# A change to a kernel

A Trainium2 kernel in Tile. Each change is traced through the code before it is run; then its result is given, and at the end why.

## The inputs

From the reference program:

~~~python
D_MODEL = 2048
BATCH = 1
SEQ = 512
DEPTH = 1
CHUNK = 64
D_MIX = D_MODEL
D_LRU = D_MIX // 2
D_POOL = D_MIX - D_LRU
LRU_HEADS = 16
LRU_HEAD_DIM = D_LRU // LRU_HEADS
CONV_WIDTH = 4
LRU_C = 8.0
POOL_WINDOWS = (2, 4, 8, 16)
POOL_GROUPS = len(POOL_WINDOWS)
POOL_GROUP_DIM = D_POOL // POOL_GROUPS
D_FF = ((8 * D_MODEL + 3 * 256 - 1) // (3 * 256)) * 256
N_MOD = 6
EPS = 1e-6
kernel_name = "hybrid_rglru_pool_swiglu_adaln"
_drawn_inputs = setup_inputs
def setup_inputs(seed: int = 0) -> dict:
    key = jax.random.key(seed)
    ks = jax.random.split(key, 24)
    f32 = jnp.float32
    nrm = lambda k, shape, s: jax.random.normal(k, shape, f32) * s
    a0 = jax.random.uniform(ks[12], (DEPTH, D_LRU), f32, 0.9, 0.999)
    s0 = a0 ** (1.0 / LRU_C)
    lam = jnp.log(s0) - jnp.log1p(-s0)
    return {
        "x": nrm(ks[0], (BATCH, SEQ, D_MODEL), 1.0),
        "c": nrm(ks[1], (BATCH, D_MODEL), 1.0),
        "w_ada": nrm(ks[2], (DEPTH, D_MODEL, N_MOD * D_MODEL), 0.5 * D_MODEL ** -0.5),
        "b_ada": nrm(ks[3], (DEPTH, N_MOD * D_MODEL), 0.02),
        "g_norm_mix": 1.0 + nrm(ks[4], (DEPTH, D_MODEL), 0.05),
        "w_in": nrm(ks[5], (DEPTH, D_MODEL, 2 * D_LRU + D_POOL), D_MODEL ** -0.5),
        "w_conv": nrm(ks[6], (DEPTH, CONV_WIDTH, D_LRU), CONV_WIDTH ** -0.5),
        "b_conv": nrm(ks[7], (DEPTH, D_LRU), 0.02),
        "w_rg_a": nrm(ks[8], (DEPTH, LRU_HEADS, LRU_HEAD_DIM, LRU_HEAD_DIM), LRU_HEAD_DIM ** -0.5),
        "b_rg_a": nrm(ks[9], (DEPTH, D_LRU), 0.02),
        "w_rg_i": nrm(ks[10], (DEPTH, LRU_HEADS, LRU_HEAD_DIM, LRU_HEAD_DIM), LRU_HEAD_DIM ** -0.5),
        "b_rg_i": nrm(ks[11], (DEPTH, D_LRU), 0.02),
        "lru_lambda": lam,
        "w_pool": nrm(ks[13], (DEPTH, POOL_GROUPS, POOL_GROUP_DIM, POOL_GROUP_DIM), POOL_GROUP_DIM ** -0.5),
        "ls_pool": 1.0 + nrm(ks[14], (DEPTH, POOL_GROUPS, POOL_GROUP_DIM), 0.1),
        "w_out": nrm(ks[15], (DEPTH, D_MIX, D_MODEL), D_MIX ** -0.5),
        "g_norm_ffn": 1.0 + nrm(ks[16], (DEPTH, D_MODEL), 0.05),
        "w_ffn_gate": nrm(ks[17], (DEPTH, D_MODEL, D_FF), D_MODEL ** -0.5),
        "w_ffn_up": nrm(ks[18], (DEPTH, D_MODEL, D_FF), D_MODEL ** -0.5),
        "w_ffn_down": nrm(ks[19], (DEPTH, D_FF, D_MODEL), D_FF ** -0.5),
        "g_norm_final": 1.0 + nrm(ks[20], (D_MODEL,), 0.05),
    }
def setup_inputs(seed=0):
    import zlib
    import numpy as np
    out = dict(_drawn_inputs(seed))
    spreads = {}
    factors = {'g_norm_mix': 3.609,
     'b_conv': 4.122,
     'b_rg_a': 25.373,
     'b_rg_i': 8.0,
     'ls_pool': 2.951,
     'g_norm_ffn': 3.991}
    for name, (base, spread) in spreads.items():
        noise = np.random.default_rng([zlib.crc32(name.encode()), seed]).standard_normal(out[name].shape)
        drawn = base * np.exp(spread * noise) if base else spread * noise
        out[name] = __import__('jax').numpy.asarray(drawn.astype(out[name].dtype))
    for name, factor in factors.items():
        out[name] = (out[name] * factor).astype(out[name].dtype)
    return out
~~~

## The kernel

This version passes the check below. Parts that the changes do not touch are left out, as marked.

~~~python
import heapq
from contextlib import ExitStack
import concourse.bass as bass
import concourse.tile as tile
from concourse import mybir
from concourse._compat import with_exitstack
from concourse.masks import make_identity
F32 = mybir.dt.float32
F32R = mybir.dt.float32r
I32 = mybir.dt.int32
AF = mybir.ActivationFunctionType
ALU = mybir.AluOpType
P = 128
D = 2048
T = 512
NT = T // P
KD = D // P
NL = KD // 2
HD = 64
EPS = 1e-6
WINDOWS = (2, 4, 8, 16)
PADW = 16
GELU_C0 = 0.7978845608028654
GELU_C1 = GELU_C0 * 0.044715
ADA_CHUNKS = (1, 1, 2, 2, 2, 2, 2, 2, 2)
GROUP_ENDS = (2, 8, 16)
HELD = 6
NFF = 5632 // 512
DOWN_BLOCKS = (3, 3, 3, 2)
BUFS = {"blk": 66, "raw": 6, "araw": 4, "hi": 3, "lo": 3, "acc": 6, "mm": 2}
SPARE = {"blk": 6}
class Program:
    QUEUES = {"tensor": "PE", "vector": "DVE", "scalar": "ACT", "gpsimd": "POOL", "sync": "SP"}
    TABLES = {AF.Sqrt: "sqrt", AF.Sigmoid: "sigmoid", AF.Exp: "exp", AF.Silu: "silu", AF.Tanh: "tanh"}
    LATENCY = {"PE": 0.2, "ACT": 0.16, "DVE": 0.13, "POOL": 0.1, "SP": 0.05}
    TABLE_LOAD = 1.28
    DMA_ISSUE, DMA_START, DMA_LAND = 0.57, 1.2, 0.9
    DMA_BUILD = 1.0
    CLOCK_TICK, CLOCK_SHARE = 3.413, 0.375
    SLACK, SLACK_DMA, SLACK_SUM = 0.05, 2.2, 4.5
    LOAD = 1.05
    AHEAD = 40.0
    RAW_AHEAD = 50.0
    SPARE_AHEAD = 40.0
    SCAN = 8
    class Queue:
        def __init__(self, prog, name):
            self.prog, self.name = prog, name
        def __getattr__(self, method):
            def record(*args, **kw):
                self.prog.add(self.name, method, args, kw)
            return record
    def __init__(self, nc, bufs, spare):
        self.nc, self.bufs, self.spare = nc, bufs, spare
        self.ops, self.tags = [], {}
        for q in self.QUEUES:
            setattr(self, q, self.Queue(self, q))
    def tile(self, pool, shape, dt, tag, name):
        t = pool.tile(shape, dt, tag=tag, bufs=self.bufs[tag], name=name)
        self.tags[t.tensor.name] = tag
        return t
    @staticmethod
    def region(ap):
        if ap.space == bass.MemoryType.DRAM:
            return ap.tensor.name, 0, P, 0, 1 << 30
        f0 = ap.offset % ap.ap[0][0]
        f1 = f0 + sum(s * (n - 1) for s, n in ap.ap[1:]) + 1
        p0 = ap.start_partition()
        return ap.tensor.name, p0, p0 + ap.shape[0], f0, f1
    def add(self, queue, method, args, kw):
        after, lead = kw.pop("after", None), kw.pop("lead", None)
# ... lines 72 to 80 left out
        reads = [v for v in ins if on_chip(v) and v.space not in (bass.MemoryType.PSUM, bass.MemoryType.DRAM) and v.shape[-1] > 1]
# ... lines 82 to 103 left out
        src = kw.get("in0") if method == "tensor_scalar" else kw.get("in_") if method == "tensor_copy" else None
# ... lines 105 to 126 left out
        at = 0.0
# ... lines 128 to 142 left out
        before = [set(op["pred"]) for op in self.ops]
# ... lines 144 to 173 left out
    def schedule(self):
# ... lines 175 to 177 left out
        users, first, last = {}, {}, {}
# ... lines 179 to 203 left out
        def lane(op):
            return op["q"], "".join(sorted(tags[x[0]] for x in op["w"] if first.get(x[0]) == op["i"]))
# ... lines 206 to 222 left out
        def buffers(op, now):
            need, when = [x[0] for x in op["w"] if x[0] in tags and x[0] not in taken], 0.0
            for name in need:
                tag = tags[name]
                late = op["due"] - shift - now
                if not free[tag] or tag == "raw" and late > self.RAW_AHEAD and not wide:
                    return need, None
                if not fits(name, self.spare.get(tag, 0) if late > self.SPARE_AHEAD else 0):
                    return need, None
                when = max(when, min(free[tag]))
            return need, when
        def push(op):
            heapq.heappush(lanes.setdefault(lane(op), []), (op["due"], op["i"]))
# ... lines 236 to 238 left out
        while left:
# ... lines 240 to 298 left out
            for name in op["tiles"]:
                users[name] -= 1
                last_use[name] = max(last_use.get(name, 0.0), end + self.LATENCY[q])
                if not users[name]:
                    free[tags[name]].append(last_use[name])
            for j in op["succ"]:
                waiting[j] -= 1
                r = ops[j]["q"]
                ready[j] = max(ready[j], end + (0.0 if r == q == "PE" else self.LATENCY[q] + 0.1 * (r == "PE")))
                if not waiting[j]:
                    push(ops[j])
        self.start = start
        return sorted(range(len(ops)), key=lambda i: (start[i], i))
    def issue(self):
        for i in self.schedule():
            queue, method, args, kw = self.ops[i]["call"]
            getattr(getattr(self.nc, queue), method)(*args, **kw)
@with_exitstack
def hybrid_trunk(ctx: ExitStack, tc: tile.TileContext, a: dict, out: bass.AP):
    ctx.enter_context(tc.nc.allow_non_contiguous_dma(reason="parameter rows"))
    const = ctx.enter_context(tc.tile_pool(name="const", bufs=1))
    pool = ctx.enter_context(tc.tile_pool(name="pool", bufs=1))
    dram = ctx.enter_context(tc.tile_pool(name="dram", bufs=1, space=bass.MemoryType.DRAM))
    psum = ctx.enter_context(tc.tile_pool(name="psum", bufs=1, space=bass.MemoryType.PSUM))
    ctx.enter_context(tc.manual_schedule())
    nc = Program(tc.nc, BUFS, SPARE)
    ids = iter(range(1 << 20))
    ts, tt, stt = nc.vector.tensor_scalar, nc.vector.tensor_tensor, nc.vector.scalar_tensor_tensor
    def padded(dt=F32):
        return nc.tile(pool, [P, PADW + T], dt, "blk", f"b{next(ids)}")
    def blk(dt=F32):
        return padded(dt)[:, 0:T]
    def stage(tag, n0, n1, dt=F32):
        t = nc.tile(pool, [P, 1024], dt, tag, f"{tag}{next(ids)}")
        return t[:, 0:n0 * n1].rearrange("p (a b) -> p a b", a=n0)
    def mmps(tag="mm"):
        return nc.tile(psum, [P, 512], F32, tag, f"{tag}{next(ids)}")
    def small(n=NL, dt=F32):
        return const.tile([P, n], dt, name=f"s{next(ids)}")
    def load(src, n0, n1, tag="raw"):
        t = stage(tag, n0, n1)
        nc.sync.dma_start(out=t, in_=src)
        return t
    def split_into(src, hi, lo):
        nc.scalar.activation(out=hi, in_=src, func=AF.Copy)
        tt(out=lo, in0=src, in1=hi.bitcast(F32), op=ALU.subtract)
    def weights(src, n0, n1):
        raw = load(src, n0, n1)
        hi, lo = stage("hi", n0, n1, F32R), stage("lo", n0, n1, F32R)
        split_into(raw, hi, lo)
        return hi, lo
    def mm3(ps, l, r, start, stop):
        nc.tensor.matmul(ps, l[0], r[0], start=start, stop=False)
        nc.tensor.matmul(ps, l[0], r[1], start=False, stop=False)
        nc.tensor.matmul(ps, l[1], r[0], start=False, stop=stop)
    def split_new(src):
        hi, lo = blk(F32R), blk(F32R)
        split_into(src, hi, lo)
        return hi, lo
    ident = const.tile([P, P], F32, name="ident")
    make_identity(tc.nc, ident)
    ones = const.tile([P, P], F32, name="ones")
    nc.vector.memset(ones, 1.0)
    ones_r = const.tile([P, P], F32R, name="ones_r")
    nc.vector.tensor_copy(out=ones_r, in_=ones)
    tiny = small(1)
    nc.vector.memset(tiny, 1e-36)
    def rows_of(src):
        return src.rearrange("(r p) -> r p", p=P)
    rows_c = const.tile([16, P], F32, name="rows_c")
    nc.sync.dma_start(out=rows_c, in_=rows_of(a["c"][0]), lead=1)
    c_act = const.tile([P, KD], F32, name="c_act")
    tp = mmps()
    nc.tensor.transpose(out=tp[:, 0:16], in_=rows_c, identity=ident[0:16, 0:16])
    nc.scalar.activation(out=c_act, in_=tp[:, 0:16], func=AF.Silu)
    def param_columns(cols, rows, srcs, lead=None):
        r = 0
        for src in srcs:
            n = src.shape[0]
            nc.sync.dma_start(out=rows[r:r + n, :], in_=src, lead=lead)
            r += n
        tp = mmps()
        nc.tensor.transpose(out=tp[:, 0:r], in_=rows, identity=ident[0:r, 0:r])
        nc.vector.tensor_copy(out=cols, in_=tp[:, 0:r])
    def rstd_from(ss, n=1, after=None):
        v, h, r, q, out = (small(n) for _ in range(5))
        nc.vector.reduce_sum(out=v, in_=ss.rearrange("p (n q) -> p n q", n=n), axis=mybir.AxisListType.X)
        ts(out=v, in0=v, scalar1=1.0 / D, scalar2=EPS, op0=ALU.mult, op1=ALU.add)
        nc.scalar.activation(out=r, in_=v, func=AF.Sqrt, after=after)
        ts(out=h, in0=v, scalar1=-0.5, scalar2=None, op0=ALU.mult)
        nc.vector.reciprocal(out=r, in_=r)
        if n == 1:
            stt(out=q, in0=r, scalar=r, in1=h, op0=ALU.mult, op1=ALU.mult)
            stt(out=out, in0=q, scalar=1.5, in1=r, op0=ALU.add, op1=ALU.mult)
        else:
            tt(out=h, in0=h, in1=r, op=ALU.mult)
            tt(out=q, in0=h, in1=r, op=ALU.mult)
            stt(out=out, in0=q, scalar=1.5, in1=r, op0=ALU.add, op1=ALU.mult)
        return out
    x2 = a["x"][0]
    xs = [[None] * 4 for _ in range(NT)]
    ss1 = small(4 * NT)
    sqrt_ready = small(1)
    nc.scalar.activation(out=sqrt_ready, in_=tiny, func=AF.Sqrt, after=c_act)
    for q in range(4):
        for t in range(NT):
            xs[t][q] = blk()
            nc.sync.dma_start(out=xs[t][q], in_=x2[t * P:(t + 1) * P, q * 512:(q + 1) * 512], lead=(0, 2, 4, 6)[q])
            ss = ss1[:, 4 * t + q:4 * t + q + 1]
            nc.scalar.activation(out=blk(), in_=xs[t][q], func=AF.Square, accum_out=ss)
    rstd1 = rstd_from(ss1, NT, after=sqrt_ready)
    xt = []
    for k in range(KD):
        ps = mmps("acc")
        for t in range(NT):
# ... lines 414 to 418 left out
    def along_tokens(rstd):
        ps, diag, row = mmps(), blk(), blk()
        for t in range(NT):
            dg = diag[:, t * P:(t + 1) * P]
            ts(out=dg, in0=ident, scalar1=rstd[t], scalar2=None, op0=ALU.mult)
            nc.tensor.matmul(ps[:, t * P:(t + 1) * P], ones, dg, start=True, stop=True)
        nc.scalar.activation(out=row, in_=ps, func=AF.Copy)
        return row
    def shifted(k):
        full = xt[k]
        if k == 0:
            hi, lo, sc, bi = blk(F32R), blk(F32R), gs[0][:, 0:1], sh[0][:, 0:1]
            nc.scalar.activation(out=hi, in_=full, func=AF.Identity, scale=sc, bias=bi)
            ts(out=full, in0=full, scalar1=sc, scalar2=bi, op0=ALU.mult, op1=ALU.add)
            tt(out=lo, in0=full, in1=hi.bitcast(F32), op=ALU.subtract)
            return hi, lo
        nc.scalar.activation(out=full, in_=full, func=AF.Identity, scale=gs[0][:, k:k + 1], bias=sh[0][:, k:k + 1])
        return split_new(full)
    w_ada = a["w_ada"][0].rearrange("(ko p) (s n) -> p ko s n", p=P, s=6)
    cols_a = const.tile([P, 96], F32, name="cols_a")
    cols_b = const.tile([P, 72], F32, name="cols_b")
    sh = [const.tile([P, KD], F32, name=f"sh{i}") for i in range(2)]
    gs = [const.tile([P, KD], F32, name=f"gs{i}") for i in range(2)]
    def ada_fma(acc, w, k):
        col = c_act[:, k:k + 1]
        if k == 0:
            ts(out=acc, in0=w, scalar1=col, scalar2=None, op0=ALU.mult)
        else:
            stt(out=acc, in0=w, scalar=col, in1=acc, op0=ALU.mult, op1=ALU.add)
    def ada_columns(which, k0, nk):
        nc_ = nk * P
        acc = blk()[:, 0:2 * nc_]
        nko = 512 // nc_
        for ko in range(0, KD, nko):
            w = nc.tile(pool, [P, 1024], F32, "araw", f"araw{next(ids)}").rearrange("p (s a b) -> p s a b", s=2, a=nko)
            for i in range(2):
                nc.sync.dma_start(out=w[:, i], in_=w_ada[:, ko:ko + nko, 3 * which + i, k0 * P:k0 * P + nc_],
                                  lead=5 if which + k0 == 0 else None)
            for i in range(nko):
                ada_fma(acc.rearrange("p (s b) -> p s b", s=2), w[:, :, i, :], ko + i)
        ps = mmps()
        for j in range(2 * nk):
            nc.tensor.matmul(ps[:, j:j + 1], acc[:, j * P:(j + 1) * P], ones[:, 0:1], start=True, stop=True)
        b0 = which * 32 + k0
        g = gs[which][:, k0:k0 + nk]
        tt(out=g, in0=ps[:, nk:2 * nk], in1=cols_a[:, b0 + 16:b0 + 16 + nk], op=ALU.add)
        tt(out=sh[which][:, k0:k0 + nk], in0=ps[:, 0:nk], in1=cols_a[:, b0:b0 + nk], op=ALU.add)
        gn = 64 + 16 * which + k0
        stt(out=g, in0=g, scalar=1.0, in1=cols_a[:, gn:gn + nk], op0=ALU.add, op1=ALU.mult)
    def ada_rows(which, q):
        acc, bias = blk(), blk()
        col = (which * 3 + 2) * D + q * 512
        nc.sync.dma_start(out=bias, in_=a["b_ada"][:, col:col + 512].broadcast_to([P, 512]))
        for ko in range(0, KD, 2):
            w = load(w_ada[:, ko:ko + 2, 3 * which + 2, q * 512:(q + 1) * 512], 2, 512, "araw")
            for i in range(2):
                ada_fma(acc, w[:, i, :], ko + i)
        hi, lo = split_new(acc)
        ps = mmps()
        nc.tensor.matmul(ps, ones_r, hi, start=True, stop=False)
        nc.tensor.matmul(ps, ones_r, lo, start=False, stop=True)
        gt = blk()
        tt(out=gt, in0=ps, in1=bias, op=ALU.add)
        return gt
    w_in = a["w_in"][0].rearrange("(ko p) n -> p ko n", p=P)
    h = [None] * KD
    proj = {}
    held = {n: mmps("acc") for n in range(HELD)}
    def columns(w, k, j):
        return w[0][:, k, j * P:(j + 1) * P], w[1][:, k, j * P:(j + 1) * P]
    def held_job(k0, nk, n0, m):
        w = weights(w_in[:, k0:k0 + nk, n0 * P:(n0 + m) * P], nk, m * P)
        for k in range(nk):
            for j in range(m):
                mm3(held[n0 + j], columns(w, k, j), h[k0 + k], k0 + k == 0, k0 + k == KD - 1)
        if k0 + nk == KD:
            for n in range(n0, n0 + m):
                proj[n] = blk()
                nc.scalar.activation(out=proj[n], in_=held.pop(n), func=AF.Copy)
    def group_job(k0, nk, n0, m):
        w = weights(w_in[:, k0:k0 + nk, n0 * P:(n0 + m) * P], nk, m * P)
        for j in range(m):
            n = n0 + j
            ps = mmps("acc" if k0 + nk == KD else "mm")
            for k in range(nk):
                mm3(ps, columns(w, k, j), h[k0 + k], k == 0, k == nk - 1)
            if k0 == 0:
                if n < NL:
                    proj[n] = blk()
                else:
                    proj[n] = padded()
                    nc.gpsimd.memset(proj[n][:, 0:PADW], 0.0)
                nc.scalar.activation(out=proj[n][:, -T:], in_=ps, func=AF.Copy)
            elif k0 + nk < KD:
                dst, tmp = proj[n][:, -T:], blk()
                nc.scalar.activation(out=tmp, in_=ps, func=AF.Copy)
                tt(out=dst, in0=tmp, in1=dst, op=ALU.add)
            else:
                dst = proj[n][:, -T:]
                tt(out=dst, in0=ps, in1=dst, op=ALU.add)
    def project(n0, m):
        pss = [mmps("acc") for _ in range(m)]
        for k0 in range(0, KD, 4):
            w = weights(w_in[:, k0:k0 + 4, n0 * P:(n0 + m) * P], 4, m * P)
            for j, ps in enumerate(pss):
                for k in range(4):
                    mm3(ps, columns(w, k, j), h[k0 + k], k0 + k == 0, k0 + k == KD - 1)
        return pss
    yt = [None] * KD
    def softplus():
        lam = cols_b[:, 56:64]
        zc, kk, r, pl, y, sp, spn = (small() for _ in range(7))
        e2 = small(NL, I32)
        stt(out=zc, in0=lam, scalar=-1.0, in1=lam, op0=ALU.mult, op1=ALU.min)
        ts(out=zc, in0=zc, scalar1=-87.0, scalar2=None, op0=ALU.max)
        magic = 12582912.0
        ts(out=kk, in0=zc, scalar1=1.4426950408889634, scalar2=magic, op0=ALU.mult, op1=ALU.add)
        ts(out=kk, in0=kk, scalar1=-magic, scalar2=None, op0=ALU.add)
        stt(out=r, in0=kk, scalar=-0.693359375, in1=zc, op0=ALU.mult, op1=ALU.add)
        stt(out=r, in0=kk, scalar=2.12194440e-4, in1=r, op0=ALU.mult, op1=ALU.add)
        ts(out=pl, in0=r, scalar1=1.0 / 5040, scalar2=None, op0=ALU.mult)
        for cf in (1.0 / 720, 1.0 / 120, 1.0 / 24, 1.0 / 6, 0.5, 1.0):
            stt(out=pl, in0=pl, scalar=cf, in1=r, op0=ALU.add, op1=ALU.mult)
        ts(out=e2, in0=kk, scalar1=127.0, scalar2=8388608.0, op0=ALU.add, op1=ALU.mult)
        stt(out=y, in0=pl, scalar=1.0, in1=e2.bitcast(F32), op0=ALU.add, op1=ALU.mult)
        ts(out=r, in0=y, scalar1=2.0, scalar2=None, op0=ALU.add)
        nc.vector.reciprocal(out=r, in_=r)
        tt(out=y, in0=y, in1=r, op=ALU.mult)
        tt(out=r, in0=y, in1=y, op=ALU.mult)
        ts(out=pl, in0=r, scalar1=1.0 / 17, scalar2=None, op0=ALU.mult)
        for n in (15, 13, 11, 9, 7, 5, 3):
            stt(out=pl, in0=pl, scalar=1.0 / n, in1=r, op0=ALU.add, op1=ALU.mult)
        stt(out=pl, in0=pl, scalar=1.0, in1=y, op0=ALU.add, op1=ALU.mult)
        ts(out=zc, in0=lam, scalar1=-1.0, scalar2=0.0, op0=ALU.mult, op1=ALU.max)
        stt(out=sp, in0=pl, scalar=2.0, in1=zc, op0=ALU.mult, op1=ALU.add)
        ts(out=spn, in0=sp, scalar1=-8.0, scalar2=None, op0=ALU.mult)
        ts(out=sp, in0=sp, scalar1=4.0, scalar2=None, op0=ALU.mult)
        return sp, spn
    def gate_weights(name):
        raw = stage("raw", NL, P)
        nc.gpsimd.memset(raw, 0.0)
        src = a[name][0].rearrange("(r two) i j -> two i r j", two=2)
        nc.sync.dma_start(out=raw[0:HD, :, 0:HD], in_=src[0])
        nc.sync.dma_start(out=raw[HD:P, :, HD:P], in_=src[1])
        halves = []
        for i in range(2):
            hi, lo = (blk(F32R).rearrange("p (a b) -> p a b", a=4) for _ in range(2))
            split_into(raw[:, 4 * i:4 * i + 4, :], hi, lo)
            halves.append((hi, lo))
        return halves
    def lru_conv(j):
        xr = proj.pop(j)
        cv = blk()
        nc.scalar.activation(out=cv, in_=xr, func=AF.Identity, scale=cols_b[:, 24 + j:25 + j], bias=cols_b[:, 32 + j:33 + j])
        for s in (1, 2, 3):
            r = (3 - s) * 8 + j
            stt(out=cv[:, s:], in0=xr[:, 0:T - s], scalar=cols_b[:, r:r + 1], in1=cv[:, s:], op0=ALU.mult, op1=ALU.add)
        return cv, split_new(cv)
    def lru_gates(j, cv, parts):
        gates = []
        for g in range(2):
            ps = mmps("acc")
            wh, wl = bd[g][j // 4]
            mm3(ps, (wh[:, j % 4, :], wl[:, j % 4, :]), parts, True, True)
            gt = blk()
            nc.scalar.activation(out=gt, in_=ps, func=AF.Sigmoid, bias=cols_b[:, 40 + 8 * g + j:41 + 8 * g + j])
            gates.append(gt)
        tt(out=cv, in0=cv, in1=gates[1], op=ALU.mult)
        return gates[0], cv
    def lru_decay(j, r, cv):
        dec = blk()
        nc.scalar.activation(out=dec, in_=r, func=AF.Exp, scale=spn[:, j:j + 1])
        nc.scalar.activation(out=r, in_=r, func=AF.Tanh, scale=sp[:, j:j + 1])
        stt(out=cv, in0=dec, scalar=1.0, in1=cv, op0=ALU.add, op1=ALU.mult)
        return dec, r, cv
    def lru_scan(j, dec, u, cv):
        nc.scalar.activation(out=u, in_=u, func=AF.Sqrt, bias=tiny)
        tt(out=cv, in0=cv, in1=u, op=ALU.mult)
        nc.vector.tensor_tensor_scan(out=u, data0=dec, data1=cv, initial=0.0, op0=ALU.mult, op1=ALU.add)
        return u
    def gelu_in(ps):
        gr, t1 = blk(), blk()
        nc.scalar.activation(out=gr, in_=ps, func=AF.Copy, scale=0.5)
        nc.scalar.activation(out=t1, in_=ps, func=AF.Square)
        nc.gpsimd.tensor_scalar(out=t1, in0=t1, scalar1=2.0 * GELU_C1, scalar2=2.0 * GELU_C0, op0=ALU.mult, op1=ALU.add)
        nc.gpsimd.tensor_tensor(out=t1, in0=t1, in1=gr, op=ALU.mult)
        nc.scalar.activation(out=t1, in_=t1, func=AF.Tanh)
        return gr, t1
    def lru_out(j, hr, gr, t1):
        nc.gpsimd.tensor_tensor(out=gr, in0=gr, in1=hr, op=ALU.mult)
        stt(out=gr, in0=t1, scalar=1.0, in1=gr, op0=ALU.add, op1=ALU.mult)
        yt[j] = split_new(gr)
    w_pool = a["w_pool"][0]
    inv = const.tile([P, PADW], F32, name="inv")
    for i in range(PADW):
        nc.gpsimd.memset(inv[:, i:i + 1], 1.0 / (i + 1))
    def pool_group(g):
        w = WINDOWS[g]
        pooled = []
        for j in range(2):
            xp = proj.pop(16 + 2 * g + j)
            cur, sft = xp, 1
            while sft < w:
                nxt = padded()
                lo = 2 * sft - 1
                nc.gpsimd.tensor_tensor(out=nxt[:, lo:], in0=cur[:, lo:], in1=cur[:, lo - sft:PADW + T - sft], op=ALU.add)
                cur, sft = nxt, 2 * sft
            o = blk()
            stt(out=o, in0=cur[:, PADW:], scalar=1.0 / w, in1=xp[:, PADW:], op0=ALU.mult, op1=ALU.subtract)
            tt(out=o[:, 0:w - 1], in0=cur[:, PADW:PADW + w - 1], in1=inv[:, 0:w - 1], op=ALU.mult)
            tt(out=o[:, 0:w - 1], in0=o[:, 0:w - 1], in1=xp[:, PADW:PADW + w - 1], op=ALU.subtract)
            pooled.append(split_new(o))
        wt = weights(w_pool[g].rearrange("(ko p) n -> p ko n", p=P), 2, 256)
        for j in range(2):
            ps = mmps()
            for k in range(2):
                mm3(ps, columns(wt, k, j), pooled[k], k == 0, k == 1)
            col = cols_b[:, 64 + 2 * g + j:65 + 2 * g + j]
            hi, lo = blk(F32R), blk(F32R)
            nc.scalar.activation(out=hi, in_=ps, func=AF.Copy, scale=col)
            stt(out=lo, in0=ps, scalar=col, in1=hi.bitcast(F32), op0=ALU.mult, op1=ALU.subtract)
            yt[NL + 2 * g + j] = (hi, lo)
    b_ada = rows_of(a["b_ada"][0])
    param_columns(cols_a, const.tile([96, P], F32, name="rows_a"),
                  [b_ada[0:32, :], b_ada[48:80, :], rows_of(a["g_norm_mix"][0]), rows_of(a["g_norm_ffn"][0])],
                  lead=3)
    start = 0
    group = 0
    for ci, nk in enumerate(ADA_CHUNKS):
        ada_columns(0, start, nk)
        end = start + nk
        for k in range(start, end):
            h[k] = shifted(k)
        if end == 8:
            param_columns(cols_b, const.tile([72, P], F32, name="rows_b"),
                          [a["w_conv"][0].rearrange("i (r p) -> (i r) p", p=P), rows_of(a["b_conv"][0]), rows_of(a["b_rg_a"][0]),
                           rows_of(a["b_rg_i"][0]), rows_of(a["lru_lambda"][0]), a["ls_pool"][0].rearrange("g (r p) -> (g r) p", p=P)])
            sp, spn = softplus()
            bd = [gate_weights(name) for name in ("w_rg_a", "w_rg_i")]
        for n0 in range(0, HELD, 8 // nk):
            held_job(start, nk, n0, min(8 // nk, HELD - n0))
        if end in GROUP_ENDS and end < KD:
            gk = end - group
            m = max(1, 8 // gk)
            for base, cnt in ((HELD, NL - HELD), (2 * NL, NL)):
                for n0 in range(base, base + cnt, m):
                    group_job(group, gk, n0, min(m, base + cnt - n0))
            group = end
        start = end
    hr, gl = {}, {}
    gk = KD - group
    def branch(j):
        cv = lru_conv(j)
        hr[j] = lru_scan(j, *lru_decay(j, *lru_gates(j, *cv)))
# ... lines 673 to 684 left out
    for i, g in enumerate((3, 2, 1, 0)):
        for j, ps in zip((2 * i, 2 * i + 1), project(NL + 2 * i, 2)):
            gl[j] = gelu_in(ps)
        pool_group(g)
# ... lines 689 to 691 left out
    korder = [0, 1, 2, 3, 14, 15, 12, 13, 10, 11, 8, 9, 4, 5, 6, 7]
    x1 = [[None] * 4 for _ in range(NT)]
    x1t = [None] * KD
    x1_kept = [[dram.tile([P, 512], F32, name=f"x1_{t}_{q}") for q in range(4)] for t in range(NT)]
    ss2 = [small(4) for _ in range(NT)]
    for q in range(4):
        pss = [mmps("acc") for _ in range(NT)]
        for i in range(0, KD, 2):
            kp = korder[i]
            w = weights(w_out[:, kp:kp + 2, q * 512:(q + 1) * 512], 2, 512)
            for t in range(NT):
                for k in range(2):
                    yk = yt[kp + k]
                    mm3(pss[t], (yk[0][:, t * P:(t + 1) * P], yk[1][:, t * P:(t + 1) * P]), (w[0][:, k, :], w[1][:, k, :]),
                        i + k == 0, i + k == KD - 1)
        gt1 = ada_rows(0, q)
        for t in range(NT):
            tmp, o = blk(), blk()
            nc.sync.dma_start(out=o, in_=x2[t * P:(t + 1) * P, q * 512:(q + 1) * 512])
            tt(out=tmp, in0=pss[t], in1=gt1, op=ALU.mult)
            tt(out=o, in0=tmp, in1=o, op=ALU.add)
            x1[t][q] = o
            nc.sync.dma_start(out=x1_kept[t][q], in_=o)
            nc.scalar.activation(out=tmp, in_=o, func=AF.Square, accum_out=ss2[t][:, q:q + 1])
        for k in range(4 * q, 4 * q + 4):
            ps = mmps()
            for t in range(NT):
                nc.tensor.transpose(out=ps[:, t * P:(t + 1) * P], in_=x1[t][q][:, (k % 4) * P:(k % 4 + 1) * P], identity=ident)
            x1t[k] = blk()
            nc.scalar.activation(out=x1t[k], in_=ps, func=AF.Copy)
        ada_columns(1, 4 * q, 2)
        ada_columns(1, 4 * q + 2, 2)
    H = T // 2
    def operands(full1, full2, kept=None):
        s1, s2 = blk(), blk()
        tt(out=s1[:, 0:H], in0=full1[:, H:T], in1=full2[:, H:T], op=ALU.subtract)
        tt(out=s1[:, H:T], in0=full1[:, 0:H], in1=s1[:, 0:H], op=ALU.subtract)
        tt(out=s2[:, 0:H], in0=full2[:, 0:H], in1=s1[:, H:T], op=ALU.subtract)
        tt(out=s2[:, H:T], in0=full1[:, H:T], in1=full1[:, 0:H], op=ALU.subtract)
        a11 = blk(F32R)
        split_into(full1[:, 0:H], a11[:, 0:H], a11[:, H:T])
        parts = [a11, *split_new(s1), *split_new(s2), *split_new(full2)]
        if kept is not None:
            for i, part in enumerate(parts):
                nc.sync.dma_start(out=kept[:, i * T:(i + 1) * T], in_=part.bitcast(F32))
        return parts
    def named(parts):
        a11, s1h, s1l, s2h, s2l, fh, fl = parts
        two = lambda hi, lo, i: (hi[:, i * H:(i + 1) * H], lo[:, i * H:(i + 1) * H])
        return {"A11": (a11[:, 0:H], a11[:, H:T]), "n1": two(s1h, s1l, 0), "s2": two(s1h, s1l, 1), "n4": two(s2h, s2l, 0),
                "n3": two(s2h, s2l, 1), "A12": two(fh, fl, 0), "A22": two(fh, fl, 1)}
    def seven(left, b, after):
        n = len(left) // 2
        chain, other, banks = [None] * n, [None] * n, {}
        def product(name, bank, start, stop, right):
            if start:
                banks[bank] = [mmps("acc") for _ in range(2)]
            for i in range(n):
                hi, lo = right(i)
                for k in range(2):
                    lh, ll = left[2 * i + k][name]
                    for j in range(2):
                        cols = slice(j * P, (j + 1) * P)
                        mm3x(banks[bank][j], (lh[:, cols], ll[:, cols]), (hi[:, k, :], lo[:, k, :]),
                             start and i + k == 0, stop and i == n - 1 and k == 1)
        def parts_of(src, sign=1.0):
            hi, lo = stage("hi", 2, 512, F32R), stage("lo", 2, 512, F32R)
            if sign > 0:
                split_into(src, hi, lo)
            else:
                nc.scalar.activation(out=hi, in_=src, func=AF.Copy, scale=-1.0)
                stt(out=lo, in0=src, scalar=-1.0, in1=hi.bitcast(F32), op0=ALU.mult, op1=ALU.subtract)
            return hi, lo
        def b11(i):
            chain[i] = load(b(i, 0, 0), 2, 512, "araw")
            return parts_of(chain[i], -1.0)
        def t1(i):
            nc.gpsimd.dma_start(out=chain[i], in_=b(i, 0, 1), accum_op=ALU.add)
            return parts_of(chain[i])
        def t2(i):
            other[i] = load(b(i, 1, 1), 2, 512)
            tt(out=chain[i], in0=chain[i], in1=other[i], op=ALU.add)
            return parts_of(chain[i])
        def b22(i):
            return parts_of(other[i])
        def t3(i):
            nc.gpsimd.dma_start(out=other[i], in_=b(i, 0, 1), accum_op=ALU.add)
            return parts_of(other[i])
        def b21(i):
            raw = load(b(i, 1, 0), 2, 512)
            stt(out=chain[i], in0=chain[i], scalar=-1.0, in1=raw, op0=ALU.mult, op1=ALU.subtract)
            return parts_of(raw)
        def t4(i):
            return parts_of(chain[i])
        product("A11", "X", True, True, b11)
        after("P1", banks)
        product("n1", "Y", True, True, t1)
        after("G5", banks)
        product("s2", "X", False, True, t2)
        after("G6", banks)
        product("n4", "Y", False, True, b22)
        after("G3", banks)
        product("n3", "X", False, True, t3)
        after("G7", banks)
        product("A12", "Z", True, True, b21)
        after("P2", banks)
        product("A22", "X", False, True, t4)
        after("G4", banks)
    def mm3x(ps, l, r, start, stop):
        for i, (x, y) in enumerate(((l[0], r[0]), (l[0], r[1]), (l[1], r[0]))):
            nc.tensor.matmul(ps, x, y, start=start and i == 0, stop=stop and i == 2, skip_group_check=True)
    rrow2 = along_tokens([rstd_from(ss2[t]) for t in range(NT)])
    def modulated(k):
        full = x1t[k]
        stt(out=full, in0=full, scalar=gs[1][:, k:k + 1], in1=rrow2, op0=ALU.mult, op1=ALU.mult)
        nc.scalar.activation(out=full, in_=full, func=AF.Identity, bias=sh[1][:, k:k + 1])
        return full
    left = []
    for i in range(KD // 4):
        for k in (4 * i, 4 * i + 1):
            left.append(named(operands(modulated(k), modulated(k + 2))))
    wg = a["w_ffn_gate"][0].rearrange("(ko p) n -> p ko n", p=P)
    wu = a["w_ffn_up"][0].rearrange("(ko p) n -> p ko n", p=P)
    wd = a["w_ffn_down"][0].rearrange("(ko p) n -> p ko n", p=P)
    f_kept = [dram.tile([P, 7 * T], F32, name=f"f{i}") for i in range(2 * NFF)]
    gt2 = [None] * 4
    def gate_up(n):
        got = {}
        def after(step, banks):
            for j in range(2):
                x, y = banks["X"][j], banks.get("Y", (None, None))[j]
                if step == "P1":
                    got["C11", j] = blk()
                    nc.scalar.activation(out=got["C11", j], in_=x, func=AF.Copy, scale=-1.0)
                elif step == "G5":
                    got["C22", j] = blk()
                    nc.scalar.activation(out=got["C22", j], in_=y, func=AF.Copy)
                elif step == "G6":
                    got["C12", j] = blk()
                    nc.scalar.activation(out=got["C12", j], in_=x, func=AF.Copy)
                elif step == "G3":
                    tt(out=got["C12", j], in0=y, in1=got["C12", j], op=ALU.add)
                elif step == "G7":
                    tt(out=got["C22", j], in0=x, in1=got["C22", j], op=ALU.add)
                elif step == "P2":
                    c = got["C11", j]
                    tt(out=c, in0=banks["Z"][j], in1=c, op=ALU.add)
                    nc.scalar.activation(out=c, in_=c, func=AF.Silu)
                    tt(out=c, in0=c, in1=got["C12", j], op=ALU.mult)
                else:
                    c = got["C21", j] = blk()
                    nc.scalar.activation(out=c, in_=x, func=AF.Silu, scale=-1.0)
                    tt(out=c, in0=c, in1=got["C22", j], op=ALU.mult)
        def b(i, row, column):
            return (wg, wu)[column][:, 4 * i + 2 * row:4 * i + 2 * row + 2, n * 512:(n + 1) * 512]
        seven(left, b, after)
        return [got["C11", 0], got["C11", 1], got["C21", 0], got["C21", 1]]
    def keep(n, f):
        ft = []
        for i in range(4):
            ps = mmps()
            for t in range(NT):
                nc.tensor.transpose(out=ps[:, t * P:(t + 1) * P], in_=f[t][:, i * P:(i + 1) * P], identity=ident)
            ft.append(blk())
            nc.scalar.activation(out=ft[i], in_=ps, func=AF.Copy)
        for i in range(2):
            operands(ft[i], ft[i + 2], f_kept[2 * n + i])
    for n in range(NFF):
        keep(n, gate_up(n))
    fsum = [[None] * 4 for _ in range(NT)]
    n0 = 0
    for bi, nb in enumerate(DOWN_BLOCKS):
        last = bi == len(DOWN_BLOCKS) - 1
        left = []
        for i in range(2 * n0, 2 * (n0 + nb)):
            parts = [blk(F32R) for _ in range(7)]
            for m, part in enumerate(parts):
                nc.sync.dma_start(out=part.bitcast(F32), in_=f_kept[i][:, m * T:(m + 1) * T])
            left.append(named(parts))
        if last:
            for q in range(4):
                gt2[q] = ada_rows(1, q)
            gfin = []
            for q in range(4):
                gfin.append(blk())
                nc.sync.dma_start(out=gfin[q], in_=a["g_norm_final"][None, q * 512:(q + 1) * 512].broadcast_to([P, 512]))
            ss = [small(4) for _ in range(NT)]
        for qp in range(2):
            qa, qb = 2 * qp, 2 * qp + 1
            def finish(t, q):
                f, o = fsum[t][q], blk()
                nc.sync.dma_start(out=o, in_=x1_kept[t][q])
                tt(out=f, in0=f, in1=gt2[q], op=ALU.mult)
                tt(out=f, in0=f, in1=o, op=ALU.add)
                nc.scalar.activation(out=o, in_=f, func=AF.Square, accum_out=ss[t][:, q:q + 1])
            def add(t, q, ps, op=ALU.add):
                tt(out=fsum[t][q], in0=fsum[t][q], in1=ps, op=op)
            def first_block(step, banks):
                for j in range(2):
                    x, y = banks["X"][j], banks.get("Y", (None, None))[j]
                    if step == "P1":
                        fsum[j][qa] = blk()
                        nc.scalar.activation(out=fsum[j][qa], in_=x, func=AF.Copy, scale=-1.0)
                    elif step == "G5":
                        fsum[j + 2][qb] = blk()
                        nc.scalar.activation(out=fsum[j + 2][qb], in_=y, func=AF.Copy)
                    elif step == "G6":
                        fsum[j][qb] = blk()
                        nc.scalar.activation(out=fsum[j][qb], in_=x, func=AF.Copy)
                    elif step == "G3":
                        add(j, qb, y)
                    elif step == "G7":
                        add(j + 2, qb, x)
                    elif step == "P2":
                        add(j, qa, banks["Z"][j])
                    else:
                        fsum[j + 2][qa] = blk()
                        nc.scalar.activation(out=fsum[j + 2][qa], in_=x, func=AF.Copy, scale=-1.0)
            def later_block(step, banks):
                for j in range(2):
                    x, y = banks["X"][j], banks.get("Y", (None, None))[j]
                    if step == "P1":
                        add(j, qa, x, ALU.subtract)
                    elif step == "G5":
                        add(j + 2, qb, y)
                    elif step == "G6":
# ... lines 918 to 928 left out
            def b(i, row, column):
                k = 4 * (n0 + i) + 2 * row
                return wd[:, k:k + 2, (qa + column) * 512:(qa + column + 1) * 512]
# ... lines 932 to 941 left out
_INS = ["x", "c", "w_ada", "b_ada", "g_norm_mix", "w_in", "w_conv", "b_conv", "w_rg_a", "b_rg_a", "w_rg_i", "b_rg_i",
        "lru_lambda", "w_pool", "ls_pool", "w_out", "g_norm_ffn", "w_ffn_gate", "w_ffn_up", "w_ffn_down", "g_norm_final"]
def kernel(**inputs):
# ... lines 945 to 949 left out
    for name in _INS:
        v = _np.ascontiguousarray(inputs[name])
        arrays[f"in_{name}"] = v
        args[name] = nc.dram_tensor(f"in_{name}", v.shape, mybir.dt.from_np(v.dtype), kind="ExternalInput").ap()
    o = nc.dram_tensor("out_0", (T, D), F32, kind="ExternalOutput").ap()
# ... lines 955 to 959 left out
~~~

## The check

Each version is built for the chip and then run in the instruction-level simulator with its race detector on. The run must end, and the outputs must be finite and agree with the reference within bounds. A version can fail by a data race, a semaphore race, a deadlock, NaN or inf, wrong values, a read of memory that it has not written, or a refusal by the build. The simulator fills memory that was never written with NaN and refuses most reads of bytes that still belong to an earlier tile. Tile gives a tile its slot at its first write; tiles of one tag take their slots in the order in which the code first writes them, while other ready work may be reordered; a deadlock over slots is found when the kernel is built. The race detector takes semaphore waits and drains, with what follows from them, as order. Queue order serves between TensorE's matmuls and transposes, except in the row-tile case below; on another engine it does not order a compute instruction's write after an earlier compute instruction's read, whatever the distance. It also counts as data races, when nothing orders them, two engines on one PSUM bank and 32-partition quadrant, reads included; two matmuls from different row tiles of one tiling mode into one bank and quadrant; and two Pool instructions in which different Q7 cores both read or both write the same 16 partitions, the cores being counted from each operand's start partition. A wait on an engine's compute instruction covers its earlier compute instructions. Most reads of SBUF or PSUM bytes last written under another tensor's name are refused, padding included.

## Change 1, to the kernel above

~~~diff
--- before.py
+++ after.py
@@ -27,7 +27,7 @@
 HELD = 6
 NFF = 5632 // 512
 DOWN_BLOCKS = (3, 3, 3, 2)
-BUFS = {"blk": 66, "raw": 6, "araw": 4, "hi": 3, "lo": 3, "acc": 6, "mm": 2}
+BUFS = {"blk": 69, "raw": 6, "araw": 4, "hi": 3, "lo": 3, "acc": 6, "mm": 2}
 SPARE = {"blk": 6}
 class Program:
     QUEUES = {"tensor": "PE", "vector": "DVE", "scalar": "ACT", "gpsimd": "POOL", "sync": "SP"}
@@ -324,10 +324,8 @@
     nc = Program(tc.nc, BUFS, SPARE)
     ids = iter(range(1 << 20))
     ts, tt, stt = nc.vector.tensor_scalar, nc.vector.tensor_tensor, nc.vector.scalar_tensor_tensor
-    def padded(dt=F32):
-        return nc.tile(pool, [P, PADW + T], dt, "blk", f"b{next(ids)}")
     def blk(dt=F32):
-        return padded(dt)[:, 0:T]
+        return nc.tile(pool, [P, T], dt, "blk", f"b{next(ids)}")
     def stage(tag, n0, n1, dt=F32):
         t = nc.tile(pool, [P, 1024], dt, tag, f"{tag}{next(ids)}")
         return t[:, 0:n0 * n1].rearrange("p (a b) -> p a b", a=n0)
@@ -365,7 +363,7 @@
     nc.vector.memset(tiny, 1e-36)
     def rows_of(src):
         return src.rearrange("(r p) -> r p", p=P)
-    rows_c = const.tile([16, P], F32, name="rows_c")
+    rows_c = blk()[0:16, 0:P]
     nc.sync.dma_start(out=rows_c, in_=rows_of(a["c"][0]), lead=1)
     c_act = const.tile([P, KD], F32, name="c_act")
     tp = mmps()
@@ -373,6 +371,7 @@
     nc.scalar.activation(out=c_act, in_=tp[:, 0:16], func=AF.Silu)
     def param_columns(cols, rows, srcs, lead=None):
         r = 0
+        rows = blk()[0:rows, 0:P]
         for src in srcs:
             n = src.shape[0]
             nc.sync.dma_start(out=rows[r:r + n, :], in_=src, lead=lead)
@@ -466,13 +465,18 @@
         gn = 64 + 16 * which + k0
         stt(out=g, in0=g, scalar=1.0, in1=cols_a[:, gn:gn + nk], op0=ALU.add, op1=ALU.mult)
     def ada_rows(which, q):
-        acc, bias = blk(), blk()
+        acc = blk()
+        for ko in range(0, KD, 2):
+            ada_rows_step(which, q, acc, ko, "araw")
+        return ada_rows_end(which, q, acc)
+    def ada_rows_step(which, q, acc, ko, tag):
+        w = load(w_ada[:, ko:ko + 2, 3 * which + 2, q * 512:(q + 1) * 512], 2, 512, tag)
+        for i in range(2):
+            ada_fma(acc, w[:, i, :], ko + i)
+    def ada_rows_end(which, q, acc):
+        bias = blk()
         col = (which * 3 + 2) * D + q * 512
         nc.sync.dma_start(out=bias, in_=a["b_ada"][:, col:col + 512].broadcast_to([P, 512]))
-        for ko in range(0, KD, 2):
-            w = load(w_ada[:, ko:ko + 2, 3 * which + 2, q * 512:(q + 1) * 512], 2, 512, "araw")
-            for i in range(2):
-                ada_fma(acc, w[:, i, :], ko + i)
         hi, lo = split_new(acc)
         ps = mmps()
         nc.tensor.matmul(ps, ones_r, hi, start=True, stop=False)
@@ -503,18 +507,14 @@
             for k in range(nk):
                 mm3(ps, columns(w, k, j), h[k0 + k], k == 0, k == nk - 1)
             if k0 == 0:
-                if n < NL:
-                    proj[n] = blk()
-                else:
-                    proj[n] = padded()
-                    nc.gpsimd.memset(proj[n][:, 0:PADW], 0.0)
-                nc.scalar.activation(out=proj[n][:, -T:], in_=ps, func=AF.Copy)
+                proj[n] = blk()
+                nc.scalar.activation(out=proj[n], in_=ps, func=AF.Copy)
             elif k0 + nk < KD:
-                dst, tmp = proj[n][:, -T:], blk()
+                dst, tmp = proj[n], blk()
                 nc.scalar.activation(out=tmp, in_=ps, func=AF.Copy)
                 tt(out=dst, in0=tmp, in1=dst, op=ALU.add)
             else:
-                dst = proj[n][:, -T:]
+                dst = proj[n]
                 tt(out=dst, in0=ps, in1=dst, op=ALU.add)
     def project(n0, m):
         pss = [mmps("acc") for _ in range(m)]
@@ -619,14 +619,14 @@
             xp = proj.pop(16 + 2 * g + j)
             cur, sft = xp, 1
             while sft < w:
-                nxt = padded()
-                lo = 2 * sft - 1
-                nc.gpsimd.tensor_tensor(out=nxt[:, lo:], in0=cur[:, lo:], in1=cur[:, lo - sft:PADW + T - sft], op=ALU.add)
+                nxt = blk()
+                nc.gpsimd.tensor_scalar(out=nxt[:, 0:sft], in0=cur[:, 0:sft], scalar1=1.0, scalar2=0.0, op0=ALU.mult, op1=ALU.add)
+                nc.gpsimd.tensor_tensor(out=nxt[:, sft:], in0=cur[:, sft:], in1=cur[:, 0:T - sft], op=ALU.add)
                 cur, sft = nxt, 2 * sft
             o = blk()
-            stt(out=o, in0=cur[:, PADW:], scalar=1.0 / w, in1=xp[:, PADW:], op0=ALU.mult, op1=ALU.subtract)
-            tt(out=o[:, 0:w - 1], in0=cur[:, PADW:PADW + w - 1], in1=inv[:, 0:w - 1], op=ALU.mult)
-            tt(out=o[:, 0:w - 1], in0=o[:, 0:w - 1], in1=xp[:, PADW:PADW + w - 1], op=ALU.subtract)
+            stt(out=o, in0=cur, scalar=1.0 / w, in1=xp, op0=ALU.mult, op1=ALU.subtract)
+            tt(out=o[:, 0:w - 1], in0=cur[:, 0:w - 1], in1=inv[:, 0:w - 1], op=ALU.mult)
+            tt(out=o[:, 0:w - 1], in0=o[:, 0:w - 1], in1=xp[:, 0:w - 1], op=ALU.subtract)
             pooled.append(split_new(o))
         wt = weights(w_pool[g].rearrange("(ko p) n -> p ko n", p=P), 2, 256)
         for j in range(2):
@@ -639,7 +639,7 @@
             stt(out=lo, in0=ps, scalar=col, in1=hi.bitcast(F32), op0=ALU.mult, op1=ALU.subtract)
             yt[NL + 2 * g + j] = (hi, lo)
     b_ada = rows_of(a["b_ada"][0])
-    param_columns(cols_a, const.tile([96, P], F32, name="rows_a"),
+    param_columns(cols_a, 96,
                   [b_ada[0:32, :], b_ada[48:80, :], rows_of(a["g_norm_mix"][0]), rows_of(a["g_norm_ffn"][0])],
                   lead=3)
     start = 0
@@ -650,7 +650,7 @@
         for k in range(start, end):
             h[k] = shifted(k)
         if end == 8:
-            param_columns(cols_b, const.tile([72, P], F32, name="rows_b"),
+            param_columns(cols_b, 72,
                           [a["w_conv"][0].rearrange("i (r p) -> (i r) p", p=P), rows_of(a["b_conv"][0]), rows_of(a["b_rg_a"][0]),
                            rows_of(a["b_rg_i"][0]), rows_of(a["lru_lambda"][0]), a["ls_pool"][0].rearrange("g (r p) -> (g r) p", p=P)])
             sp, spn = softplus()
@@ -723,6 +723,10 @@
         ada_columns(1, 4 * q + 2, 2)
     H = T // 2
     def operands(full1, full2, kept=None):
+        def parts_over(src):
+            hi, lo = blk(F32R), src.bitcast(F32R)
+            split_into(src, hi, lo)
+            return hi, lo
         s1, s2 = blk(), blk()
         tt(out=s1[:, 0:H], in0=full1[:, H:T], in1=full2[:, H:T], op=ALU.subtract)
         tt(out=s1[:, H:T], in0=full1[:, 0:H], in1=s1[:, 0:H], op=ALU.subtract)
@@ -730,7 +734,7 @@
         tt(out=s2[:, H:T], in0=full1[:, H:T], in1=full1[:, 0:H], op=ALU.subtract)
         a11 = blk(F32R)
         split_into(full1[:, 0:H], a11[:, 0:H], a11[:, H:T])
-        parts = [a11, *split_new(s1), *split_new(s2), *split_new(full2)]
+        parts = [a11, *parts_over(s1), *parts_over(s2), *(parts_over if kept is None else split_new)(full2)]
         if kept is not None:
             for i, part in enumerate(parts):
                 nc.sync.dma_start(out=kept[:, i * T:(i + 1) * T], in_=part.bitcast(F32))
@@ -814,10 +818,22 @@
     wu = a["w_ffn_up"][0].rearrange("(ko p) n -> p ko n", p=P)
     wd = a["w_ffn_down"][0].rearrange("(ko p) n -> p ko n", p=P)
     f_kept = [dram.tile([P, 7 * T], F32, name=f"f{i}") for i in range(2 * NFF)]
-    gt2 = [None] * 4
+    gt2_kept = [dram.tile([P, 512], F32, name=f"gt2_{q}") for q in range(4)]
+    def gt2_steps():
+        for q in range(4):
+            acc = blk()
+            for ko in range(0, KD, 2):
+                ada_rows_step(1, q, acc, ko, "raw")
+                yield
+            yield
+            nc.sync.dma_start(out=gt2_kept[q], in_=ada_rows_end(1, q, acc))
+            yield
+    gt2_part = gt2_steps()
     def gate_up(n):
         got = {}
         def after(step, banks):
+            if n and step in ("P1", "G5", "G3", "P2", "G4"):
+                next(gt2_part, None)
             for j in range(2):
                 x, y = banks["X"][j], banks.get("Y", (None, None))[j]
                 if step == "P1":
@@ -847,18 +863,16 @@
         seven(left, b, after)
         return [got["C11", 0], got["C11", 1], got["C21", 0], got["C21", 1]]
     def keep(n, f):
-        ft = []
-        for i in range(4):
-            ps = mmps()
-            for t in range(NT):
-                nc.tensor.transpose(out=ps[:, t * P:(t + 1) * P], in_=f[t][:, i * P:(i + 1) * P], identity=ident)
-            ft.append(blk())
-            nc.scalar.activation(out=ft[i], in_=ps, func=AF.Copy)
         for i in range(2):
-            operands(ft[i], ft[i + 2], f_kept[2 * n + i])
+            ft = [mmps() for _ in range(2)]
+            for j in range(2):
+                for t in range(NT):
+                    nc.tensor.transpose(out=ft[j][:, t * P:(t + 1) * P], in_=f[t][:, (i + 2 * j) * P:(i + 2 * j + 1) * P], identity=ident)
+            operands(*ft, f_kept[2 * n + i])
     for n in range(NFF):
         keep(n, gate_up(n))
     fsum = [[None] * 4 for _ in range(NT)]
+    gt2 = [None] * 4
     n0 = 0
     for bi, nb in enumerate(DOWN_BLOCKS):
         last = bi == len(DOWN_BLOCKS) - 1
@@ -869,8 +883,6 @@
                 nc.sync.dma_start(out=part.bitcast(F32), in_=f_kept[i][:, m * T:(m + 1) * T])
             left.append(named(parts))
         if last:
-            for q in range(4):
-                gt2[q] = ada_rows(1, q)
             gfin = []
             for q in range(4):
                 gfin.append(blk())
@@ -879,6 +891,9 @@
         for qp in range(2):
             qa, qb = 2 * qp, 2 * qp + 1
             def finish(t, q):
+                if gt2[q] is None:
+                    gt2[q] = blk()
+                    nc.sync.dma_start(out=gt2[q], in_=gt2_kept[q])
                 f, o = fsum[t][q], blk()
                 nc.sync.dma_start(out=o, in_=x1_kept[t][q])
                 tt(out=f, in0=f, in1=gt2[q], op=ALU.mult)
~~~

### Trace

**Step 1. The hunks, in order.**
- `BUFS`: `blk` goes from 66 to 69 slots.
- `padded` is removed. `blk` becomes a whole `[P, T]` tile, 2048 bytes per partition instead of 528 × 4 = 2112.
- `rows_c` and the `rows` of `param_columns` move from `const` to `blk` slices.
- `ada_rows` splits into `ada_rows_step` (tag chosen by the caller) and `ada_rows_end`.
- `group_job`: the zero padding and its memset go.
- `pool_group`: unpadded doubling sums, with a Pool `tensor_scalar` copying the head columns.
- The `param_columns` calls pass 96 and 72.
- `operands`: `parts_over` writes `lo` over the source; `full2` does so only when `kept is None`.
- `gt2_kept` in DRAM and the generator `gt2_steps`, driven from `after` in `gate_up`.
- `keep`: the transposed tiles stay in PSUM (tag `mm`) and go directly to `operands`.
- `gt2` is loaded lazily in `finish`; the four late `ada_rows` calls go.

**Step 2. Space.** Tag `blk` was 66 × 2112 = 139392 bytes and is now 69 × 2048 = 141312, so +1920. Three `const` row tiles of 512 bytes go, −1536. The net is +384. Stages: `raw` 24576, `araw` 16384, `hi` and `lo` 12288 each, 65536 together. With `blk` that is 206848. Named constants are 1536 + 64 + 384 + 288 + 256 + 64 = 2592. The printed smalls, at 32 bytes each with `ss1` at 64, are about 1.4 KiB before the left-out tail. The limit is about 212,800, and what stands printed fits. The tail's tiles are left out, but they do not change.

**Step 3. Is a whole tile accepted where a slice was used?** `e2.bitcast(F32)` works on a `small()` tile, `nc.tile(...).rearrange` is already used in `ada_columns`, and `mmps()` tiles are passed whole as operands. The new uses of `blk` need nothing else.

**Step 4. Row tiles.** `rows = blk()[0:rows, 0:P]` evaluates the integer before rebinding it. For 96 rows the sources are 32 + 32 + 16 + 16 = 96. For 72 they are 32 + 8 + 8 + 8 + 8 + 8 = 72. The DMAs write every row that the transpose reads.

**Step 5. Does the pool sum stay right without padding?** For w = 2, `nxt[:, 0:1]` copies `cur` and `nxt[:, 1:]` adds the left neighbour. For w = 16 the trips have `sft` 1, 2, 4, 8; each writes `[0:sft]` and `[sft:512]`, so all 512 columns are written. Column t < 15 holds the sum of t + 1 values, and `inv[:, t]` is 1/(t+1). The last trip reads `cur[:, 0:504]` against `cur[:, 8:]`, equal lengths. Both Pool instructions start at partition 0 over 128 partitions, so each Q7 core stays on its own 16 partitions. Here GPSIMD touches only SBUF. `proj[n]` is fully written by the ACT copy for `k0 == 0`. This place holds.

**Step 6. Does `gt2_steps` finish?** Each q yields eight times for `ko` 0, 2, …, 14, once bare, then once after the DMA: 10 per q, 40 in all. `after` advances it five times per n for n = 1..10, which is 50. The store of q = 3 is traced on advance 40, at the end of n = 8. All four DRAM tiles are written before `finish` reads them under the same names.

**Step 7. Can `raw` run out?** `t2` leaves `other[0..3]` live, four `raw` slots, through `n3`. At `G3` one more is loaded and consumed: five of six. At `G5` none of `other` is live yet. The count closes.

**Step 8. Can `blk` run out?** `left` holds 8 × 7 = 56 tiles. Within `keep`, four `f` tiles and, per i, `s1`, `s2`, `a11`, two `hi`, and the `hi`, `lo` of `full2` make 7. With one `acc` that is 56 + 4 + 7 + 1 = 68 of 69. The i = 0 parts drain through their DMAs before i = 1 needs slots. In `ada_rows_end`, `acc`, `bias`, `hi`, `lo` make four beside at most 8 in `got`: 68. Then `gt` follows once `lo` has been computed and `acc` is freed. The hold-back rule in `fits` is left out; no printed line shows a cycle.

**Step 9. Is `parts_over` safe in place?** `split_into(src, hi, lo)` reads `src` on ACT, then on DVE computes `lo = src - hi` into the same elements. The overlap is exact, element on element. For `full2` with `kept is None`, the reads building `s1` and `s2` are traced earlier, and Tile places the waits. The bytes are written through an F32R view before the matmul reads them.

**Step 10. What memories do the operands of `keep` lie in?** `ft = [mmps() for _ in range(2)]` gives two PSUM tiles, and `operands(*ft, f_kept[2 * n + i])` passes both. Before, `ft.append(blk())` and an ACT copy put them in SBUF. Inside `operands`, for n = 0, i = 0:
- `tt(out=s1[:, 0:H], in0=full1[:, H:T], in1=full2[:, H:T], ...)`: both inputs in PSUM.
- `tt(out=s1[:, H:T], in0=full1[:, 0:H], in1=s1[:, 0:H], ...)`: one.
- `tt(out=s2[:, 0:H], in0=full2[:, 0:H], in1=s1[:, H:T], ...)`: one.
- `tt(out=s2[:, H:T], in0=full1[:, H:T], in1=full1[:, 0:H], ...)`: both in PSUM.

`tt` is `nc.vector.tensor_tensor`. The PSUM page of the Trainium skill says that a VectorE instruction may take at most one tensor input from PSUM; given two, trn2 reads the second as zeros and reports no error. The other PSUM readers there are legal: `split_into` takes one PSUM input beside an SBUF `hi`.

**Step 11. What follows in numbers?** With A = `full1` and B = `full2`, split into halves 1 and 2, `s1[0:H]` becomes A2 instead of A2 − B2. Then `s1[H:T]` becomes A1 − A2 instead of A1 − A2 + B2, `s2[0:H]` is off by B2, and `s2[H:T]` becomes A2 instead of A2 − A1. All are finite. They go into `f_kept`, then into every block of the down projection as the `n1`, `s2`, `n4` and `n3` factors. The products no longer cancel, so the FFN output is wrong by about its own size, for all 11 values of n and both i. No later line corrects it.

**Step 12. Does anything stop it earlier?** The skill's account is of silent zeros, not a refusal. A builder refusal for the same operands remains possible, but no printed line shows one. PSUM slots: `mm` has two, i = 0 takes both, and i = 1 waits until the operand reads end; nothing inside `operands` asks for a third.

**Step 13. Weighing.** Pool sums, generator count, slots, space and in-place splits close. The two-PSUM subtractions are met on every schedule, in every trip of `keep`. The forecast is finite wrong values, with a build refusal of the same instruction as the nearest alternative.

Verdict before the run: it gives wrong values (chance of passing: 14 in 100).

### Result

The version was refused by the build.

~~~text
AssertionError: tensor_tensor: in0 and in1 cannot both be in PSUM; an instruction reads at most one non-scalar input from PSUM (copy one to SBUF first)
  line 971, in kernel: hybrid_trunk(tc, args, o)
  line 956, in hybrid_trunk: nc.issue()
  line 315, in issue: getattr(getattr(self.nc, queue), method)(*args, **kw)
~~~

## Trying a fix

Step 10 found this fault: the message's in0 and in1 are `full1[:, H:T]` with `full2[:, H:T]`, or `full1[:, H:T]` with `full1[:, 0:H]`, both from `mmps()`. One SBUF copy of `full1[:, H:T]`, placed in `s2[:, H:T]`, serves both subtractions without another slot.

~~~diff
--- before.py
+++ after.py
@@ -729,8 +729,9 @@
             return hi, lo
         s1, s2 = blk(), blk()
-        tt(out=s1[:, 0:H], in0=full1[:, H:T], in1=full2[:, H:T], op=ALU.subtract)
+        nc.scalar.activation(out=s2[:, H:T], in_=full1[:, H:T], func=AF.Copy)
+        tt(out=s1[:, 0:H], in0=s2[:, H:T], in1=full2[:, H:T], op=ALU.subtract)
         tt(out=s1[:, H:T], in0=full1[:, 0:H], in1=s1[:, 0:H], op=ALU.subtract)
         tt(out=s2[:, 0:H], in0=full2[:, 0:H], in1=s1[:, H:T], op=ALU.subtract)
-        tt(out=s2[:, H:T], in0=full1[:, H:T], in1=full1[:, 0:H], op=ALU.subtract)
+        tt(out=s2[:, H:T], in0=s2[:, H:T], in1=full1[:, 0:H], op=ALU.subtract)
         a11 = blk(F32R)
         split_into(full1[:, 0:H], a11[:, 0:H], a11[:, H:T])
~~~

Each `tensor_tensor` in `operands` now reads at most one PSUM tile, and both differences keep their fp32 values. The in-place write overlaps its input exactly, after `s1` has read it. The count of `blk` and `mm` tiles is unchanged. The extra ACT operation makes ACT the first writer of `s2`, which may shift the scheduler's order of slots. A slot deadlock or another fault behind the refusal remains possible, but a pass is the likelier outcome. Chance of passing: 82 in 100.

The patched version was refused by the build.

~~~text
DOES NOT COMPILE: [INTERNAL_ERROR] [NCC_INLA001] Unhandled exception with message: === BIR verification failed ===
Reason: Instruction output is consumed by FP32r matmult I-6951 but is not rounded to FP32r
Instruction: I-6825
Opcode: TensorTensor
Instruction Source: (TensorTensor: I-6825)Source Kernel "kernel:"File "kernel.py",line 315
Output index: 0
Argument AP:
Access Pattern: [[512,128],[1,256]]
Offset: 0
Memory Location: {b960_1059}@SB<0,60096>(128x2048)#Internal DebugInfo: <b960_1059||[128, 512]>
[cut]
~~~

### A second try, on top of the first

The first fault is gone; the back end now shows another that it hid. A TensorTensor writes columns 0 to 255 of `b960_1059` in plain F32, and an FP32r matmul reads that tile. In `operands`, `parts_over` makes `lo` an F32R view of `src`, so `s1` and `s2` carry F32 results first and the rounded remainder later. The verifier counts the earlier write, although it is overwritten. Both tiles have such a first-half write. With `kept is None` these parts go straight into `left` and the matmuls; `full2` has the same slip. Those calls need fresh `lo` tiles. In `keep` the parts only leave by DMA, so there the overlay of `s1` and `s2` can stay, with its slot count. The message is cut.

~~~diff
--- before.py
+++ after.py
@@ -736,5 +736,6 @@
         a11 = blk(F32R)
         split_into(full1[:, 0:H], a11[:, 0:H], a11[:, H:T])
-        parts = [a11, *parts_over(s1), *parts_over(s2), *(parts_over if kept is None else split_new)(full2)]
+        split = split_new if kept is None else parts_over
+        parts = [a11, *split(s1), *split(s2), *split_new(full2)]
         if kept is not None:
             for i, part in enumerate(parts):
~~~

Every tile that `left` hands to the FP32r matmuls from `operands` is again written only in F32R. The `keep` path keeps its 68 of 69 `blk` slots. While `left` is built, the last pair needs at most 49 + 7 parts, `s1`, `s2`, two `x1t` tiles and `rrow2`, 61 in all. The risks are a verifier that follows the overlaid parts through DRAM, and a fault not yet reached in the simulator. Chance of passing: 80 in 100.

The patched version passed the check.

The pass confirms both patches together: at most one PSUM tensor input per subtraction, and only F32R writes into the tiles that `operands` gives to `left`. The run of the first try tested the first patch alone: the first refusal was gone and the second appeared. No run tested the second patch alone, and the patched version was not run on a chip. It cures both faults. While `left` is built it gives up the overlay of `s1`, `s2` and `full2`; there the ACT copy into `s2[:, H:T]` is not needed, since `full1` lies in SBUF.

## Why change 1 failed

The rule that decides the first refusal is one PSUM tensor input per instruction. The builder checks it, and the Trainium skill's PSUM page gives the same limit for VectorE. Before the change, `nc.scalar.activation(out=ft[i], in_=ps, func=AF.Copy)` put all four tiles into SBUF first.

The second refusal gives another rule: the output of a compute instruction such as this TensorTensor, if the verifier finds it consumed by an FP32r matmul, must be rounded to FP32r, an output that is overwritten later included. A DMA load through an F32 view, `nc.sync.dma_start(out=part.bitcast(F32), ...)`, fills the F32R tiles of the down projection and passed before and after. `split_new` met it before the change, with `hi` and `lo` in fresh F32R tiles, so the F32 source was never the tile that the matmul read. `parts_over` took that away for the calls that feed `left`. An in-place split whose parts only go out by DMA passed.

The build refuses this version, so no program exists and nothing reaches a chip.

The trace in hindsight. Step 10 found the instructions and the limit. Step 12 drew the wrong outcome from them: "The skill's account is of silent zeros, not a refusal." It let the page's "report no error", which speaks of the chip, weigh against a refusal by the builder, and asked for a printed line showing one. The check's own list names a refusal by the build as a way to fail. These operands break a rule of the hardware, and their memory spaces are visible in `mmps()` and `operands(*ft, ...)` when the call is built. So a refusal by the build should have ranked above wrong values in step 13.

Step 11's values recount correctly, but no run reaches them. The totals of steps 2, 6 and 8 also recount: 206848 bytes, 40 advances, 68 slots. Step 8 leaves out the phase that builds `left`, while `x1t` is still live.

Step 9 missed the second fault. It judged the in-place split by the order of the bytes: "The bytes are written through an F32R view before the matmul reads them." It did not ask which other writes the tile receives, and the F32 subtractions into `s1` and `s2` are such writes. Step 13 then counted the in-place splits as closed. The patched version keeps them in `keep` alone.

To carry over. When a change drops a PSUM-to-SBUF copy, count the PSUM tensor inputs of every VectorE instruction that reads the tile. Where two are visible from the operands at build time, forecast a refusal by the build before wrong values. When a change writes an F32R operand over its own source, look at every instruction that writes that tile, not only the last before the matmul.
